# A change to a kernel

A Trainium2 kernel in Tile for eight cores. Each change is traced through the code before it is run; then its result is given, and at the end why.

## The inputs

From the reference program:

~~~python
D_MODEL = 1024
BATCH = 1
SEQ = 1024
DEPTH = 1
SSD_D_INNER = 1024
SSD_HEAD_DIM = 64
SSD_HEADS = SSD_D_INNER // SSD_HEAD_DIM
SSD_GROUPS = 2
SSD_D_STATE = 128
SSD_CONV = 4
SSD_CHUNK = 128
SSD_CONV_DIM = SSD_D_INNER + 2 * SSD_GROUPS * SSD_D_STATE
SSD_NORM_EPS = 1e-5
DA_HEADS = 8
DA_HEAD_DIM = 64
DA_WIDTH = DA_HEADS * 2 * DA_HEAD_DIM
ROPE_THETA = 500000.0
ROPE_DIM = DA_HEAD_DIM // 4
Q_BLOCK = 128
SUBLN_EPS = 1e-5
D_FF = 2816
FFN_CONV = 3
N_BRANCH = 2
NORM_EPS = 1e-6
IN_SPLITS = (
    SSD_D_INNER,
    SSD_D_INNER + SSD_CONV_DIM,
    SSD_D_INNER + SSD_CONV_DIM + SSD_HEADS,
    SSD_D_INNER + SSD_CONV_DIM + SSD_HEADS + DA_WIDTH,
    SSD_D_INNER + SSD_CONV_DIM + SSD_HEADS + 2 * DA_WIDTH,
    SSD_D_INNER + SSD_CONV_DIM + SSD_HEADS + 3 * DA_WIDTH,
)
IN_WIDTH = SSD_D_INNER + SSD_CONV_DIM + SSD_HEADS + 3 * DA_WIDTH + N_BRANCH * D_MODEL
kernel_name = 'hybrid_ssd_diffattn_gated_convffn'
~~~

The reference program's inputs, by name, type and shape, before any split over the cores:

~~~text
x: bfloat16 [1, 1024, 1024]
c: bfloat16 [1, 1024]
w_ada: bfloat16 [1, 1024, 6144]
b_ada: bfloat16 [1, 6144]
pre_norm1_w: bfloat16 [1, 1024]
w_in: bfloat16 [1, 1024, 7696]
conv_ssd_w: bfloat16 [1, 4, 1536]
conv_ssd_b: bfloat16 [1, 1536]
dt_bias: bfloat16 [1, 16]
a_log: bfloat16 [1, 16]
d_skip: bfloat16 [1, 16]
ssd_norm_w: bfloat16 [1, 1024]
w_ssd_o: bfloat16 [1, 1024, 1024]
lambda_q1: bfloat16 [1, 64]
lambda_k1: bfloat16 [1, 64]
lambda_q2: bfloat16 [1, 64]
lambda_k2: bfloat16 [1, 64]
subln_w: bfloat16 [1, 128]
w_attn_o: bfloat16 [1, 1024, 1024]
w_out: bfloat16 [1, 1024, 1024]
post_norm1_w: bfloat16 [1, 1024]
pre_norm2_w: bfloat16 [1, 1024]
w_up: bfloat16 [1, 1024, 5632]
conv_ffn_w: bfloat16 [1, 3, 5632]
conv_ffn_b: bfloat16 [1, 5632]
w_down: bfloat16 [1, 2816, 1024]
post_norm2_w: bfloat16 [1, 1024]
~~~

## The kernel

This version passes the check below.

~~~python
import numpy as np
import ml_dtypes
import concourse.bass as bass
import concourse.tile as tile
from concourse import mybir
AF = mybir.ActivationFunctionType
ALU = mybir.AluOpType
BF = mybir.dt.bfloat16
F32 = mybir.dt.float32
AX = mybir.AxisListType.X
ALL = [list(range(8))]
NEG = -1.0e30
def input_shard_spec():
    return {}
def _const_bf():
    p = np.arange(128)
    ident = np.eye(128)
    u = (p[:, None] <= p[None, :]).astype(np.float32)
    sl = (p[:, None] > p[None, :]).astype(np.float32)
    mq = np.where(p[None, :] > p[:, None], NEG, 0.0)
    mk = np.where(p[:, None] > p[None, :], NEG, 0.0)
    ones = np.ones((128, 128))
    return np.concatenate([ident, u, sl, mq, mk, ones], axis=1).astype(ml_dtypes.bfloat16)
def _const_q():
    p = np.zeros((128, 128))
    for s in range(2):
        for j in range(8):
            p[64 * s + 8 + j, 64 * s + j] = -1.0
            p[64 * s + j, 64 * s + 8 + j] = 1.0
    pos = np.arange(1024, dtype=np.float32)
    inv = np.power(np.float32(500000.0), -np.arange(0, 16, 2, dtype=np.float32) / np.float32(16.0)).astype(np.float32)
    ang = (inv[:, None] * pos[None, :]).astype(np.float32)
    co, si = np.ones((128, 1024)), np.zeros((128, 1024))
    for s in range(2):
        for j in range(2):
            co[64 * s + 8 * j:64 * s + 8 * j + 8] = np.cos(ang)
            si[64 * s + 8 * j:64 * s + 8 * j + 8] = np.sin(ang)
    return np.concatenate([p, co, si], axis=1).astype(ml_dtypes.bfloat16)
def kernel(tc, ins, outs):
    nc = tc.nc
    V, S, G, T, Y = nc.vector, nc.scalar, nc.gpsimd, nc.tensor, nc.sync
    out = outs[0]
    pid = nc.partition_id()
    def dep(inst, on):
        tc.add_manual_dep(
            inst.ins, on.ins.name,
            mybir.DependencyInfo(mybir.DependencyClass.Sync, mybir.DependencyReason.DATA),
            reason="stream")
    chain = []
    def stream(out_ap, in_ap, depth=3):
        i = Y.dma_start(out=out_ap, in_=in_ap)
        if len(chain) >= depth:
            dep(i, chain[-depth])
        chain.append(i)
        return i
    with tc.sbuf_pool(name="c", bufs=1) as cp, tc.sbuf_pool(name="w", bufs=1) as wp, \
            tc.sbuf_pool(name="t", bufs=2) as tp, tc.psum_pool(name="ps", bufs=3) as pp:
        def ps(shape, dt=F32, name="ps"):
            return pp.tile(shape, dt, tag="ps", name=name, bufs=3)
        def ps2(name="S"):
            return pp.tile([128, 1024], F32, tag="S", name=name, bufs=2)
        TAGS = {"qb": ("pT", 4), "qr": ("pT", 4), "b512": ("pT", 4), "jk5": ("jk", 2)}
        def tt(shape, dt, name, bufs=2):
            tag, bufs = TAGS.get(name, (name, bufs))
            return tp.tile(shape, dt, tag=tag, name=name, bufs=bufs)
        R2 = 54 * 1024
        PR = R2
        P2 = PR + 32 * 1024
        HR = P2 + 40 * 1024
        def at(shape, dt, name, off):
            return wp.tile(shape, dt, name=name, offset=off)
        ada1 = at([128, 8, 256], BF, "ada1", 0)
        xt = [at([128, 1024], BF, f"xt{i}", 4096 + 2048 * i) for i in range(8)]
        wbc = at([128, 8, 512], BF, "wbc", 20480)
        wqkv = at([128, 8, 386], BF, "wqkv", 28672)
        wxs = at([128, 8, 128], BF, "wxs", 34880)
        wz = at([128, 8, 128], BF, "wz", 36928)
        wg = at([128, 8, 256], BF, "wg", 38976)
        ada2 = at([128, 8, 512], BF, "ada2", 46 * 1024)
        wso = at([128, 8, 1024], BF, "wso", PR)
        wao = at([128, 8, 1024], BF, "wao", PR + 16384)
        wout = at([128, 8, 1024], BF, "wout", 36 * 1024)
        slots = [4096 * i for i in range(9)] + [P2 + 4096 * i for i in range(10)] + [PR + 4096 * i for i in range(8)]
        slots += [36 * 1024 + 4096 * i for i in range(4)] + [0, 4096]
        wup = [at([128, 8, 256], BF, f"wup{i}", slots[i]) for i in range(22)]
        wdn = [at([128, 2, 1024], BF, f"wdn{i}", slots[22 + i]) for i in range(11)]
        og = at([128, 8, 1024], BF, "og", 16384)
        hTo = at([128, 8, 131], BF, "hTo", 43072)
        dgx = [at([128, 128], BF, f"dg{i}", 45184 + 256 * i) for i in range(7)] + [cp.tile([128, 128], BF, name="dg7")]
        gsend = at([128, 8, 2, 128], BF, "gsend", HR + 16448)
        fT = at([128, 22, 128], BF, "fT", HR + 16448)
        xr = at([128, 1027], BF, "xr", P2)
        xc = at([128, 1024], F32, "xc", P2 + 2080)
        xth = at([128, 1024], BF, "xth", P2 + 6176)
        bsend = at([128, 8, 3, 128], BF, "bsend", P2 + 8224)
        bcx = at([128, 4, 128], F32, "bcx", P2 + 14368)
        dec = at([128, 2, 8, 128], BF, "dec", P2)
        cbm = at([128, 8, 128], BF, "cbm", P2 + 4096)
        pvb = at([128, 8, 128], BF, "pvb", P2 + 6144)
        xdt = at([128, 16, 64], BF, "xdt", P2 + 8192)
        xde = at([128, 16, 64], BF, "xde", P2 + 10240)
        lax = at([128, 8, 2, 64], BF, "lax", P2 + 12288)
        eaT = at([128, 1024], BF, "eaT", P2 + 14336)
        B0 = P2 + 16416
        kT = at([128, 1024], BF, "kT", B0)
        qT = at([128, 1024], BF, "qT", B0 + 2048)
        cq = at([128, 2048], BF, "cq", B0 + 4096)
        va = at([128, 8, 128], BF, "va", B0 + 8192)
        brecv = at([128, 8, 3, 128], BF, "brecv", B0 + 10272)
        sz = at([128, 1024], BF, "sz", B0 + 16416)
        xsT = at([128, 1024], BF, "xsT", B0 + 18464)
        ysend = at([128, 8, 128], BF, "ysend", B0 + 20512)
        hT = at([128, 8, 1027], BF, "hT", HR)
        x1 = at([128, 1024], F32, "x1", HR)
        yn = at([128, 8, 128], BF, "yn", HR + 4096)
        ms_ = at([128, 8, 128], BF, "ms_", HR + 6144)
        mT = at([128, 8, 128], BF, "mT", HR + 8192)
        x1b = at([128, 1024], BF, "x1b", HR + 10240)
        hT2 = at([128, 8, 130], BF, "hT2", HR + 12288)
        x2 = at([128, 1024], BF, "x2", HR + 14368)
        w_ada = ins["w_ada"][0]
        w_in = ins["w_in"][0]
        w_up = ins["w_up"][0]
        xd_ = ins["x"][0]
        def kp(ap):
            return ap.rearrange("(k p) n -> p k n", p=128)
        def r128(v):
            return v.rearrange("(k p) -> k p", p=128)
        t1 = cp.tile([106, 128], BF, name="t1")
        S.dma_start(out=t1[0:8, :], in_=r128(ins["c"][0]))
        xo = cp.tile([128, 1024], BF, name="xo")
        stream(xo[:], xd_[bass.ds(pid * 128, 128), :])
        cb = cp.tile([128, 768], BF, name="cb")
        S.dma_start(out=cb[:], in_=nc.inline_tensor(_const_bf(), name="cbf")[:, :])
        IDN, U, SL, MQ, MK, ONE = [cb[:, 128 * i:128 * i + 128] for i in range(6)]
        S.dma_start(out=t1[16:24, :], in_=r128(ins["pre_norm2_w"][0]))
        S.dma_start(out=t1[8:16, :], in_=r128(ins["pre_norm1_w"][0]))
        S.dma_start(out=t1[24:72, :], in_=r128(ins["b_ada"][0]))
        stream(ada1[:], kp(w_ada[:, bass.ds(pid * 256, 256)]))
        for i in range(8):
            stream(xt[i][:], xd_[128 * i:128 * i + 128, :], 4)
        for j, o in enumerate((2576, 3600)):
            stream(wqkv[:, :, 128 * j:128 * j + 128], kp(w_in[:, bass.ds(pid * 128 + o, 128)]))
        pq_ = cp.tile([128, 128], BF, name="pq_")
        cqd = nc.inline_tensor(_const_q(), name="cqd")
        Y.dma_start(out=pq_[:], in_=cqd[:, 0:128])
        stream(cq[:], cqd[:, 128:2176])
        stream(wqkv[:, :, 256:384], kp(w_in[:, bass.ds(pid * 128 + 4624, 128)]))
        stream(wqkv[:, :, 384:386], kp(w_in[:, bass.ds(pid * 2 + 2560, 2)]))
        stream(wbc[:], kp(w_in[:, 2048:2560]))
        stream(wxs[:], kp(w_in[:, bass.ds(pid * 128 + 1024, 128)]))
        stream(ada2[:], kp(w_ada[:, bass.ds(pid * 512 + 2048, 512)]))
        stream(wz[:], kp(w_in[:, bass.ds(pid * 128, 128)]))
        for j, o in enumerate((5648, 6672)):
            stream(wg[:, :, 128 * j:128 * j + 128], kp(w_in[:, bass.ds(pid * 128 + o, 128)]))
        def ld(w, n, depth=2):
            for q in range(4):
                stream(w[:, 2 * q:2 * q + 2, :], kp(ins[n][0][256 * q:256 * q + 256, :]), depth)
        def ld_up(i, depth=2):
            o = 256 * (i // 2) + 2816 * (i % 2)
            stream(wup[i][:], kp(w_up[:, o:o + 256]), depth)
        def ld_dn(i):
            stream(wdn[i][:], kp(ins["w_down"][0][256 * i:256 * i + 256, :]))
        ld(wso, "w_ssd_o")
        ld(wao, "w_attn_o")
        nhalf = cp.tile([128, 8], F32, name="nhalf")
        V.memset(nhalf[:], -0.5)
        def rsqrt(dst, src, scale, eps, name):
            n = src.shape[-1]
            tmp = tt([128, n], F32, "rs" + name)
            V.tensor_scalar(tmp[:], src, scale, eps, ALU.mult, ALU.add)
            G.tensor_tensor(dst, tmp[:], nhalf[:, 0:n], ALU.pow)
        pc = ps([128, 8], BF)
        T.transpose(pc[:], t1[0:8, :], IDN[0:8, 0:8])
        ct = cp.tile([128, 8], F32, name="ct")
        V.tensor_copy(ct[:], pc[:])
        cth = cp.tile([128, 8], F32, name="cth")
        S.activation(cth[:], ct[:], AF.Tanh, scale=0.5)
        csl = cp.tile([128, 8], BF, name="csl")
        V.scalar_tensor_tensor(csl[:], cth[:], 1.0, ct[:], ALU.add, ALU.mult)
        def modvec(wt, nb, name, extra=None):
            nt = nb + (extra is not None)
            ms = cp.tile([128, nt], F32, name="ms" + name)
            if extra is not None:
                extra(ms[:, nb:nt])
            pm = ps([128, nb])
            for j in range(nb):
                for k in range(8):
                    T.matmul(pm[:, j:j + 1], lhsT=wt[:, k, 128 * j:128 * j + 128], rhs=csl[:, k:k + 1], start=k == 0, stop=k == 7)
            V.tensor_scalar(ms[:, 0:nb], pm[:], 0.5, None, ALU.mult)
            mg = cp.tile([128, 8, nt], F32, name="mg" + name)
            with tc.collective(replica_groups=ALL, shared_outs=[mg[:]], sems=1) as cc:
                inc = cc.remote_dma_broadcast_einops(mg[:], ms[:], remote_sem=cc.sems[0], repeat="R p f -> S p R f")
                cc.wait_inc(cc.sems[0], inc, acquire=[mg[:]])
            return mg
        def own_scale(dst):
            ssx = cp.tile([128, 1], F32, name="ssx")
            jk = tt([128, 1024], BF, "jk")
            S.activation(jk[:], xo[:], AF.Square, accum_out=ssx[:])
            rsqrt(dst, ssx[:], 1.0 / 1024, 1e-6, "x")
        m1 = modvec(ada1, 2, "1", own_scale)
        pt0 = ps([128, 72], BF)
        T.transpose(pt0[:], t1[0:72, :], IDN[0:72, 0:72])
        PT0 = cp.tile([128, 72], F32, name="PT0")
        V.tensor_copy(PT0[:], pt0[:])
        wu = ps([128, 512])
        for _ in range(12):
            T.matmul(wu[:], lhsT=IDN, rhs=cb[:, 0:512], start=True, stop=True)
        V.memset(hT[:, :, 0:3], 0.0)
        sh1 = cp.tile([128, 8], F32, name="sh1")
        A1 = cp.tile([128, 8], F32, name="A1")
        for j in range(4):
            first_dg = V.tensor_scalar(dgx[j][:], IDN, m1[:, j, 2:3], None, ALU.mult)
        V.tensor_tensor(sh1[:].rearrange("p (r j) -> p r j", j=2), m1[:, 0:4, 0:2], PT0[:, 24:32].rearrange("p (r j) -> p r j", j=2), ALU.add)
        V.tensor_tensor(A1[:].rearrange("p (r j) -> p r j", j=2), m1[:, 4:8, 0:2], PT0[:, 32:40].rearrange("p (r j) -> p r j", j=2), ALU.add)
        V.scalar_tensor_tensor(A1[:], A1[:], 1.0, PT0[:, 8:16], ALU.add, ALU.mult)
        for j in range(4, 8):
            V.tensor_scalar(dgx[j][:], IDN, m1[:, j, 2:3], None, ALU.mult)
        for g in range(2):
            for k in range(8):
                if k % 4 == 0:
                    big = ps2()
                px = big[:, 512 * (k % 2):512 * (k % 2) + 512] if k % 4 < 2 else ps([128, 512])
                for i in range(4):
                    T.matmul(px[:, 128 * i:128 * i + 128], lhsT=xt[4 * g + i][:, 128 * k:128 * k + 128], rhs=dgx[4 * g + i][:], start=True, stop=True)
                dst = hT[:, k, 3 + 512 * g:3 + 512 * g + 512]
                if k % 2 == 0:
                    S.activation(dst, px[:, 0:512], AF.Identity, bias=sh1[:, k:k + 1], scale=A1[:, k:k + 1])
                else:
                    V.tensor_scalar(dst, px[:, 0:512], A1[:, k:k + 1], sh1[:, k:k + 1], ALU.mult, ALU.add)
        def rows(dst, src):
            dep(G.dma_start(out=dst, in_=src), first_dg)
        rows(t1[72:76, :], r128(ins["conv_ssd_b"][0, 1024:1536]))
        for j in range(4):
            rows(t1[76 + 4 * j:80 + 4 * j, :], r128(ins["conv_ssd_w"][0, j, 1024:1536]))
        rows(t1[92:93, :], ins["conv_ssd_b"][:, bass.ds(pid * 128, 128)])
        rows(t1[93:97, :], ins["conv_ssd_w"][0, :, bass.ds(pid * 128, 128)])
        rows(t1[97:105, :], r128(ins["ssd_norm_w"][0]))
        rows(t1[105:106, :], ins["subln_w"][:, :])
        lamv = cp.tile([128, 4, 64], BF, name="lamv")
        for j, n in enumerate(("lambda_q1", "lambda_k1", "lambda_q2", "lambda_k2")):
            rows(lamv[:, j, :], ins[n][0, :].partition_broadcast(128))
        dtv = cp.tile([128, 2, 2], BF, name="dtv")
        rows(dtv[:, 0, :], ins["dt_bias"][0, bass.ds(pid * 2, 2)].partition_broadcast(128))
        rows(dtv[:, 1, :], ins["a_log"][0, bass.ds(pid * 2, 2)].partition_broadcast(128))
        dsk = cp.tile([128, 1], BF, name="dsk")
        for h in range(2):
            rows(dsk[64 * h:64 * h + 64, :], ins["d_skip"][0, bass.ds(pid * 2 + h, 1)].partition_broadcast(64))
        pn_w = cp.tile([16, 128], BF, name="pn_w")
        rows(pn_w[0:8, :], r128(ins["post_norm1_w"][0]))
        rows(pn_w[8:16, :], r128(ins["post_norm2_w"][0]))
        t2 = cp.tile([88, 128], BF, name="t2")
        t3 = cp.tile([88, 128], BF, name="t3")
        for j in range(2):
            rows(t2[44 * j:44 * j + 44, :], r128(ins["conv_ffn_w"][0, j]))
        rows(t3[0:44, :], r128(ins["conv_ffn_w"][0, 2]))
        rows(t3[44:88, :], r128(ins["conv_ffn_b"][0]))
        pt = ps([128, 106], BF)
        T.transpose(pt[:], t1[:], IDN[0:106, 0:106])
        PT1 = cp.tile([128, 106], F32, name="PT1")
        V.tensor_copy(PT1[:], pt[:])
        hw = cp.tile([128, 25], F32, name="hw")
        V.tensor_scalar(hw[:], PT1[:, 72:97], 0.5, None, ALU.mult)
        def qk_proj(j, g):
            p_ = ps2()
            for k in range(8):
                T.matmul(p_[:, 0:512], lhsT=wqkv[:, k, 128 * j:128 * j + 128], rhs=hT[:, k, 3 + 512 * g:515 + 512 * g], start=k == 0, stop=k == 7)
            qb = tt([128, 512], BF, "qb")
            S.activation(qb[:], p_[:, 0:512], AF.Copy, scale=0.125 if j == 0 else 1.0)
            return qb
        def qk_rot(j, g, qb):
            dst = (qT, kT)[j]
            sl_ = slice(512 * g, 512 * g + 512)
            p2_ = ps([128, 512])
            T.matmul(p2_[:], lhsT=pq_[:], rhs=qb[:], start=True, stop=True)
            qr = tt([128, 512], BF, "qr")
            V.tensor_tensor(qr[:], p2_[:], cq[:, 1024 + 512 * g:1536 + 512 * g], ALU.mult)
            V.tensor_tensor(dst[:, sl_], qb[:], cq[:, sl_], ALU.mult)
            V.tensor_tensor(dst[:, sl_], dst[:, sl_], qr[:], ALU.add)
        dtr = cp.tile([128, 8, 2], F32, name="dtr")
        def v_tiles(i0, n):
            p_ = ps([128, 3, 130])
            for i in range(n):
                for k in range(8):
                    t0 = 3 + 128 * (i0 + i)
                    T.matmul(p_[:, i, :], lhsT=hT[:, k, t0:t0 + 128], rhs=wqkv[:, k, 256:386], start=k == 0, stop=k == 7)
            S.copy(va[:, i0:i0 + n, :], p_[:, 0:n, 0:128])
            V.tensor_copy(dtr[:, i0:i0 + n, :], p_[:, 0:n, 128:130])
        V.memset(xr[:, 0:3], 0.0)
        def xs_half(g):
            px = ps([128, 512])
            for k in range(8):
                T.matmul(px[:], lhsT=wxs[:, k, :], rhs=hT[:, k, 3 + 512 * g:515 + 512 * g], start=k == 0, stop=k == 7)
            S.copy(xr[:, 3 + 512 * g:515 + 512 * g], px[:])
            S.activation(xc[:, 512 * g:512 * g + 512], px[:], AF.Identity, bias=hw[:, 20:21], scale=hw[:, 24:25])
        def a2a(dst, src):
            with tc.collective(replica_groups=ALL, shared_outs=[dst], sems=1) as cc:
                inc = cc.remote_dma_broadcast_einops(dst, src, remote_sem=cc.sems[0], rearrange="R p S f -> S p R f")
                cc.wait_inc(cc.sems[0], inc, acquire=[dst])
        q0 = qk_proj(0, 0)
        k0 = qk_proj(1, 0)
        qk_rot(0, 0, q0)
        q1 = qk_proj(0, 1)
        qk_rot(1, 0, k0)
        k1 = qk_proj(1, 1)
        qk_rot(0, 1, q1)
        v_tiles(0, 3)
        qk_rot(1, 1, k1)
        V.tensor_copy(hTo[:], hT[:, :, bass.ds(pid * 128, 131)])
        for b2 in range(2):
            pb = ps([128, 2, 131])
            for j in range(2):
                b = 2 * b2 + j
                for k in range(8):
                    T.matmul(pb[:, j, :], lhsT=wbc[:, k, 128 * b:128 * b + 128], rhs=hTo[:, k, :], start=k == 0, stop=k == 7)
            for j in range(2):
                b = 2 * b2 + j
                S.activation(bcx[:, b, :], pb[:, j, 3:131], AF.Identity, bias=hw[:, b:b + 1], scale=hw[:, 16 + b:17 + b])
                for tap in range(3):
                    V.scalar_tensor_tensor(bcx[:, b, :], pb[:, j, tap:tap + 128], hw[:, 4 + 4 * tap + b:5 + 4 * tap + b], bcx[:, b, :], ALU.mult, ALU.add)
        bct = cp.tile([128, 4, 128], BF, name="bct")
        S.activation(bct[:], bcx[:], AF.Tanh)
        bcs = cp.tile([128, 4, 128], BF, name="bcs")
        V.scalar_tensor_tensor(bcs[:].rearrange("p a b -> p (a b)"), bct[:].rearrange("p a b -> p (a b)"), 1.0, bcx[:].rearrange("p a b -> p (a b)"), ALU.add, ALU.mult)
        pbt = ps([128, 2, 128], BF)
        for g in range(2):
            T.transpose(pbt[:, g, :], bcs[:, g, :], IDN)
        for g in range(2):
            for j in range(2):
                V.tensor_copy(bsend[:, 4 * g:4 * g + 4, j, :], bcs[:, g + 2 * j, :].unsqueeze(1).to_broadcast([128, 4, 128]))
            S.copy(bsend[:, 4 * g:4 * g + 4, 2, :], pbt[:, g, :].unsqueeze(1).to_broadcast([128, 4, 128]))
        a2a(brecv[:].rearrange("p r a b -> p r (a b)"), bsend[:].rearrange("p r a b -> p r (a b)"))
        xs_half(0)
        v_tiles(3, 3)
        v_tiles(6, 2)
        xs_half(1)
        m2_ = modvec(ada2, 4, "2")
        for i in range(9):
            ld_up(i)
        lj = cp.tile([128, 64], F32, name="lj")
        ls = cp.tile([128, 2], F32, name="ls")
        for j in range(2):
            V.scalar_tensor_tensor(lj[:], lamv[:, 2 * j, :], 1.0, lamv[:, 2 * j + 1, :], ALU.mult, ALU.mult, accum_out=ls[:, j:j + 1])
        le = cp.tile([128, 2], F32, name="le")
        S.activation(le[:], ls[:], AF.Exp)
        lamc = cp.tile([128, 2], F32, name="lamc")
        V.memset(lamc[:, 0:1], 1.0)
        V.scalar_tensor_tensor(lamc[:, 1:2], le[:, 1:2], -0.2, le[:, 0:1], ALU.add, ALU.subtract)
        av = cp.tile([128, 2], F32, name="av")
        S.activation(av[:], dtv[:, 1, :], AF.Exp)
        sub8 = cp.tile([128, 1], F32, name="sub8")
        V.tensor_scalar(sub8[:], PT1[:, 105:106], 0.8, None, ALU.mult)
        asend = cp.tile([128, 8, 128], BF, name="asend")
        att = {}
        def sA(i):
            cols = 128 * (i + 1)
            pS = [ps2(), ps2()]
            for lo in range(0, cols, 512):
                hi = min(cols, lo + 512)
                for s in range(2):
                    T.matmul(pS[s][:, lo:hi], lhsT=qT[64 * s:64 * s + 64, 128 * i:128 * i + 128], rhs=kT[64 * s:64 * s + 64, lo:hi], start=True, stop=hi != cols)
            for s in range(2):
                T.matmul(pS[s][:, cols - 128:cols], lhsT=IDN, rhs=MQ, start=False, stop=True)
            nm = tt([128, 2], F32, "nm")
            sm = tt([128, 2], F32, "sm")
            pr = [tt([128, 1024], BF, "P", 4) for _ in range(2)]
            for s in range(2):
                V.reduce_max(nm[:, s:s + 1], pS[s][:, 0:cols], axis=AX, negate=True)
                S.activation(pr[s][:, 0:cols], pS[s][:, 0:cols], AF.Exp, bias=nm[:, s:s + 1], accum_out=sm[:, s:s + 1])
            rc = tt([128, 2], F32, "rc")
            V.reciprocal(rc[:], sm[:])
            V.tensor_tensor(rc[:], rc[:], lamc[:], ALU.mult)
            dg = tt([128, 2, 128], BF, "dga")
            for s in range(2):
                V.tensor_scalar(dg[:, s, :], IDN, rc[:, s:s + 1], None, ALU.mult)
            att[i] = (pr, dg)
        def sC(i):
            pr, dg = att[i]
            if i % 4 == 3:
                att["o"] = pp.tile([128, 4, 128], F32, tag="o", name="po", bufs=1)
            po = att["o"]
            pbs = []
            for b0 in range(0, i + 1, 4):
                nb = min(4, i + 1 - b0)
                pt_ = ps([128, 4, 128])
                for j in range(b0, b0 + nb):
                    for s in range(2):
                        T.matmul(pt_[:, j - b0, :], lhsT=pr[s][:, 128 * j:128 * j + 128], rhs=dg[:, s, :], start=s == 0, stop=s == 1)
                pb_ = tt([128, 4, 128], BF, "pT", 4)
                if b0:
                    V.tensor_copy(pb_[:, 0:nb, :], pt_[:, 0:nb, :])
                else:
                    S.copy(pb_[:, 0:nb, :], pt_[:, 0:nb, :])
                pbs.append((b0, nb, pb_))
            for b0, nb, pb_ in pbs:
                for j in range(b0, b0 + nb):
                    T.matmul(po[:, i % 4, :], lhsT=pb_[:, j - b0, :], rhs=va[:, j, :], start=j == 0, stop=j == i)
            att[i] = po
            oq = tt([128, 128], BF, "oq")
            so = tt([128, 1], F32, "so")
            S.activation(oq[:], po[:, i % 4, :], AF.Square, accum_out=so[:])
            ro = tt([128, 1], F32, "ro")
            rsqrt(ro[:], so[:], 1.0 / 128, 1e-5, "o")
            obb = tt([128, 128], BF, "obb")
            V.tensor_scalar(obb[:], po[:, i % 4, :], ro[:], None, ALU.mult)
            att[i] = obb
        def sD(i):
            pt2 = ps([128, 128], BF)
            T.transpose(pt2[:], att[i][:], IDN)
            V.tensor_scalar(asend[:, i, :], pt2[:], sub8[:], None, ALU.mult)
        dt = cp.tile([128, 8, 2], F32, name="dt")
        la = cp.tile([128, 8, 2], F32, name="la")
        de = cp.tile([128, 2, 8, 2], F32, name="de")
        pv = [cp.tile([128, 128], F32, name=f"pv{j}") for j in range(2)]
        dD = cp.tile([128, 128], BF, name="dD")
        dskf = cp.tile([128, 1], F32, name="dskf")
        yrecv = cp.tile([128, 8, 128], BF, name="yrecv")
        grecv = cp.tile([128, 8, 2, 128], BF, name="grecv")
        GB = cp.tile([128, 2, 1024], BF, name="GB")
        CF = cp.tile([128, 4, 44], F32, name="CF")
        A2 = cp.tile([128, 8], F32, name="A2")
        mod2 = cp.tile([128, 32], F32, name="mod2")
        sh2 = mod2[:, 8:16]
        def f_dt():
            dtb = dtv[:, 0, :].unsqueeze(1).to_broadcast([128, 8, 2])
            V.tensor_tensor(dt[:], dtr[:], dtb, ALU.add)
            S.activation(dt[:], dt[:], AF.Softplus)
            V.scalar_tensor_tensor(la[:], dt[:], -1.0, av[:].unsqueeze(1).to_broadcast([128, 8, 2]), ALU.mult, ALU.mult)
            lab = cp.tile([128, 8, 2], BF, name="lab")
            V.tensor_copy(lab[:], la[:])
            pd = ps([128, 32])
            labf = lab[:].rearrange("p c h -> p (c h)")
            T.matmul(pd[:, 0:16], lhsT=SL, rhs=labf, start=True, stop=True)
            T.matmul(pd[:, 16:32], lhsT=ONE, rhs=labf, start=True, stop=True)
            S.activation(de[:].rearrange("p a c h -> p (a c h)"), pd[:], AF.Exp)
            att["lab"] = lab
        def f_conv():
            for tap in range(3):
                V.scalar_tensor_tensor(xc[:], xr[:, tap:tap + 1024], hw[:, 21 + tap:22 + tap], xc[:], ALU.mult, ALU.add)
            S.activation(xth[:], xc[:], AF.Tanh)
            V.scalar_tensor_tensor(xsT[:], xth[:], 1.0, xc[:], ALU.add, ALU.mult)
            V.tensor_copy(dskf[:], dsk[:])
            V.tensor_scalar(dD[:], IDN, dskf[:], None, ALU.mult)
        def f_z(g):
            pz = ps([128, 512])
            for k in range(8):
                T.matmul(pz[:], lhsT=wz[:, k, :], rhs=hT[:, k, 3 + 512 * g:515 + 512 * g], start=k == 0, stop=k == 7)
            zt = tt([128, 512], F32, "f512", 3)
            S.activation(zt[:], pz[:], AF.Tanh, scale=0.5)
            V.scalar_tensor_tensor(sz[:, 512 * g:512 * g + 512], zt[:], 1.0, pz[:], ALU.add, ALU.mult)
        def f_ea():
            V.tensor_copy(lax[:], att["lab"][:].unsqueeze(3).to_broadcast([128, 8, 2, 64]))
            for g in range(2):
                pe = ps([128, 512])
                for c in range(4):
                    T.matmul(pe[:, 128 * c:128 * c + 128], lhsT=lax[:, 4 * g + c].rearrange("p h d -> p (h d)"), rhs=U, start=True, stop=True)
                S.activation(eaT[:, 512 * g:512 * g + 512], pe[:], AF.Exp)
        def f_dec(h):
            for g in range(2):
                pe = ps([128, 4, 128])
                for c in range(4):
                    am = tt([128, 128], BF, "am", 4)
                    G.tensor_scalar(am[:], SL, la[:, 4 * g + c, h:h + 1], None, ALU.mult)
                    T.matmul(pe[:, c, :], lhsT=am[:], rhs=U, start=True, stop=True)
                S.activation(dec[:, h, 4 * g:4 * g + 4, :], pe[:], AF.Exp)
        def f_xt():
            pxt = ps([128, 8, 128], BF)
            for c in range(8):
                T.transpose(pxt[:, c, :], xsT[:, 128 * c:128 * c + 128], IDN)
            V.tensor_tensor(xdt[:], pxt[:].rearrange("p c (h d) -> p (c h) d", h=2), dt[:].rearrange("p c h -> p (c h)").unsqueeze(2).to_broadcast([128, 16, 64]), ALU.mult)
            V.tensor_tensor(xde[:], xdt[:], de[:, 0].rearrange("p c h -> p (c h)").unsqueeze(2).to_broadcast([128, 16, 64]), ALU.mult)
        def f_cb():
            for g in range(2):
                pcb = ps([128, 4, 128])
                for c in range(4):
                    T.matmul(pcb[:, c, :], lhsT=brecv[:, 4 * g + c, 0, :], rhs=brecv[:, 4 * g + c, 1, :], start=True, stop=True)
                V.tensor_tensor(cbm[:, 4 * g:4 * g + 4, :], pcb[:], U.unsqueeze(1).to_broadcast([128, 4, 128]), ALU.mult)
        def f_wt():
            for h in range(2):
                V.tensor_tensor(dec[:, h], cbm[:], dec[:, h], ALU.mult)
        def f_state():
            V.memset(pvb[:, 0, :], 0.0)
            for g in range(2):
                pst = ps([128, 4, 128])
                for c in range(4):
                    cc_ = 4 * g + c
                    if cc_ == 7:
                        continue
                    T.matmul(pst[:, c, :], lhsT=brecv[:, cc_, 2, :], rhs=xde[:, 2 * cc_:2 * cc_ + 2, :].rearrange("p h d -> p (h d)"), start=True, stop=True)
                for c in range(4):
                    cc_ = 4 * g + c
                    if cc_ == 7:
                        continue
                    new, old = pv[(cc_ + 1) % 2], pv[cc_ % 2]
                    if cc_ == 0:
                        V.tensor_copy(new[:], pst[:, c, :])
                    else:
                        for h in range(2):
                            V.scalar_tensor_tensor(new[:, 64 * h:64 * h + 64], old[:, 64 * h:64 * h + 64], de[:, 1, cc_, h:h + 1], pst[:, c, 64 * h:64 * h + 64], ALU.mult, ALU.add)
                    G.tensor_copy(pvb[:, cc_ + 1, :], new[:])
        def f_y(g):
            p1 = ps([128, 512])
            p2 = ps([128, 512])
            T.matmul(p1[:], lhsT=dD[:], rhs=xsT[:, 512 * g:512 * g + 512], start=True, stop=False)
            for c in range(4):
                cc_ = 4 * g + c
                for h in range(2):
                    T.matmul(p1[64 * h:64 * h + 64, 128 * c:128 * c + 128], lhsT=xdt[:, 2 * cc_ + h, :], rhs=dec[:, h, cc_, :], start=False, stop=c == 3)
                T.matmul(p2[:, 128 * c:128 * c + 128], lhsT=pvb[:, cc_, :], rhs=brecv[:, cc_, 1, :], start=True, stop=True)
            ya = tt([128, 512], F32, "f512", 3)
            V.tensor_tensor(ya[:], p2[:], eaT[:, 512 * g:512 * g + 512], ALU.mult)
            V.tensor_tensor(ya[:], ya[:], p1[:], ALU.add)
            V.scalar_tensor_tensor(ysend[:, 4 * g:4 * g + 4, :].rearrange("p a b -> p (a b)"), ya[:], 0.5, sz[:, 512 * g:512 * g + 512], ALU.mult, ALU.mult)
            if g == 1:
                a2a(yrecv[:], ysend[:])
        def f_gate(a, g):
            pg = ps([128, 512])
            for k in range(8):
                T.matmul(pg[:], lhsT=wg[:, k, 128 * a:128 * a + 128], rhs=hT[:, k, 3 + 512 * g:515 + 512 * g], start=k == 0, stop=k == 7)
            S.activation(gsend[:, 4 * g:4 * g + 4, a, :], pg[:].rearrange("p (r t) -> p r t", r=4), AF.Tanh, scale=0.5)
            if a == 1 and g == 1:
                a2a(grecv[:].rearrange("p r a t -> p r (a t)"), gsend[:].rearrange("p r a t -> p r (a t)"))
                V.tensor_scalar(grecv[:], grecv[:], 0.5, 0.5, ALU.mult, ALU.add)
        def f_gb():
            m2 = m2_[:].rearrange("p r j -> p (r j)")
            V.tensor_tensor(mod2[:], m2, PT1[:, 40:72], ALU.add)
            V.scalar_tensor_tensor(A2[:], mod2[:, 16:24], 1.0, PT1[:, 16:24], ALU.add, ALU.mult)
            ppn = ps([128, 16], BF)
            T.transpose(ppn[:], pn_w[:], IDN[0:16, 0:16])
            g12 = cp.tile([128, 16], BF, name="g12")
            V.scalar_tensor_tensor(g12[:, 0:8], mod2[:, 0:8], 32.0, ppn[:, 0:8], ALU.mult, ALU.mult)
            V.scalar_tensor_tensor(g12[:, 8:16], mod2[:, 24:32], 32.0, ppn[:, 8:16], ALU.mult, ALU.mult)
            pgr = ps([16, 128], BF)
            T.transpose(pgr[:], g12[:], IDN)
            gr = cp.tile([16, 128], BF, name="gr")
            V.tensor_copy(gr[:], pgr[:])
            for a in range(2):
                for hf in range(2):
                    pgb = ps([128, 512])
                    for c in range(4):
                        j = 8 * a + 4 * hf + c
                        T.matmul(pgb[:, 128 * c:128 * c + 128], lhsT=IDN[0:16, j:j + 1].to_broadcast([16, 128]), rhs=gr[:], start=True, stop=True)
                    S.copy(GB[:, a, 512 * hf:512 * hf + 512], pgb[:])
            for j, t_ in enumerate((t2, t3)):
                pcf = ps([128, 88], BF)
                T.transpose(pcf[:], t_[:], IDN[0:88, 0:88])
                V.tensor_copy(CF[:, 2 * j:2 * j + 2, :].rearrange("p a b -> p (a b)"), pcf[:])
        def f_yn():
            y2 = tt([128, 8, 128], BF, "jk")
            V.tensor_tensor(y2[:], yrecv[:], yrecv[:], ALU.mult)
            pss = ps([128, 2])
            for g in range(2):
                for r in range(4):
                    T.matmul(pss[:, g:g + 1], lhsT=y2[:, 4 * g + r, :], rhs=ONE[:, 0:1], start=r == 0, stop=r == 3)
            yrs = tt([128, 2], F32, "yrs")
            rsqrt(yrs[:], pss[:], 1.0 / 512, 1e-5, "y")
            dgy = tt([128, 2, 128], BF, "dga")
            py = ps([128, 2, 128])
            for g in range(2):
                V.tensor_scalar(dgy[:, g, :], IDN, yrs[:, g:g + 1], None, ALU.mult)
                T.matmul(py[:, g, :], lhsT=ONE, rhs=dgy[:, g, :], start=True, stop=True)
            for r in range(8):
                V.scalar_tensor_tensor(yn[:, r, :], yrecv[:, r, :], PT1[:, 97 + r:98 + r], py[:, r // 4, :], ALU.mult, ALU.mult)
        def f_so(hf):
            pz = ps([128, 4, 128])
            for c in range(4):
                for r in range(8):
                    T.matmul(pz[:, c, :], lhsT=wso[:, r, 512 * hf + 128 * c:512 * hf + 128 * c + 128], rhs=yn[:, r, :], start=r == 0, stop=r == 7)
            V.tensor_tensor(ms_[:, 4 * hf:4 * hf + 4, :], pz[:], grecv[:, 4 * hf:4 * hf + 4, 0, :], ALU.mult)
        def f_early():
            for i in range(9, 13):
                ld_up(i)
        def f_wout():
            ld(wout, "w_out")
        fill = [
            lambda: f_z(0), f_ea, lambda: f_z(1), lambda: f_dec(0), lambda: f_gate(0, 0), lambda: f_dec(1),
            f_xt, lambda: f_gate(0, 1), f_cb, lambda: f_gate(1, 0), f_wt, f_state, lambda: f_gate(1, 1), f_wout,
            lambda: f_y(0), lambda: f_y(1), f_early, f_gb, f_yn, lambda: f_so(0), lambda: f_so(1)]
        n_fill = [0]
        def more(n):
            for _ in range(n):
                if n_fill[0] < len(fill):
                    fill[n_fill[0]]()
                    n_fill[0] += 1
        E_ = mybir.EngineType
        with tc.manual_schedule(engines={E_.PE, E_.Activation, E_.DVE}):
            f_dt()
            f_conv()
            order = list(range(7, -1, -1))
            for x_, i in enumerate(order):
                sA(i)
                more(1)
                if x_ >= 2:
                    sD(order[x_ - 2])
                if x_ >= 1:
                    sC(order[x_ - 1])
                more(1)
            sD(1)
            sC(0)
            sD(0)
        arecv = cp.tile([128, 8, 128], BF, name="arecv")
        a2a(arecv[:], asend[:])
        more(len(fill))
        pm = ps2()
        first = None
        for hf in range(2):
            p_a = ps([128, 4, 128])
            for c in range(4):
                for r in range(8):
                    i = T.matmul(p_a[:, c, :], lhsT=wao[:, r, 512 * hf + 128 * c:512 * hf + 128 * c + 128], rhs=arecv[:, r, :], start=r == 0, stop=r == 7)
                    first = first or i
            mb = tt([128, 4, 128], BF, "b512")
            gsl = slice(4 * hf, 4 * hf + 4)
            V.tensor_tensor(mb[:], p_a[:], grecv[:, gsl, 1, :], ALU.mult)
            V.tensor_tensor(mT[:, gsl, :], mb[:], ms_[:, gsl, :], ALU.add)
            for r in range(4 * hf, 4 * hf + 4):
                for h2 in range(2):
                    T.matmul(pm[:, 512 * h2:512 * h2 + 512], lhsT=mT[:, r, :], rhs=wout[:, r, 512 * h2:512 * h2 + 512], start=r == 0, stop=r == 7)
        for i in range(13, 19):
            ld_up(i, 3)
            if i == 13:
                dep(chain[-1], first)
        for i in range(19, 22):
            ld_up(i, 3)
        for i in range(9):
            ld_dn(i)
        def row_rsqrt(halves, name):
            st = tt([128, 2], F32, "st" + name)
            for hf in range(2):
                jk = tt([128, 512], BF, "jk5")
                S.activation(jk[:], halves[hf], AF.Square, accum_out=st[:, hf:hf + 1])
            sm = tt([128, 1], F32, "sm" + name)
            V.tensor_scalar(sm[:], st[:, 0:1], st[:, 1:2], 1024e-6, ALU.add, ALU.add)
            r = tt([128, 1], F32, "r" + name)
            G.tensor_tensor(r[:], sm[:], nhalf[:, 0:1], ALU.pow)
            return r
        rm = row_rsqrt([pm[:, 0:512], pm[:, 512:1024]], "m")
        xas = []
        for hf in range(2):
            xa = tt([128, 512], F32, "f512", 3)
            V.tensor_tensor(xa[:], pm[:, 512 * hf:512 * hf + 512], GB[:, 0, 512 * hf:512 * hf + 512], ALU.mult)
            xas.append(xa)
        for hf in range(2):
            sl_ = slice(512 * hf, 512 * hf + 512)
            V.scalar_tensor_tensor(x1b[:, sl_], xas[hf][:], rm[:], xo[:, sl_], ALU.mult, ALU.add)
        st2 = tt([128, 2], F32, "sth")
        for hf in range(2):
            jk = tt([128, 512], BF, "jk5")
            S.activation(jk[:], x1b[:, 512 * hf:512 * hf + 512], AF.Square, accum_out=st2[:, hf:hf + 1])
        sm2 = tt([128, 1], F32, "smh")
        V.tensor_scalar(sm2[:], st2[:, 0:1], st2[:, 1:2], 1024e-6, ALU.add, ALU.add)
        r2 = tt([128, 1], F32, "rh")
        G.tensor_tensor(r2[:], sm2[:], nhalf[:, 0:1], ALU.pow)
        dg2 = cp.tile([128, 128], BF, name="dg2")
        V.tensor_scalar(dg2[:], IDN, r2[:], 32.0, ALU.mult, ALU.mult)
        for hf in range(2):
            ph = ps([128, 4, 128])
            for c in range(4):
                k = 4 * hf + c
                T.matmul(ph[:, c, :], lhsT=x1b[:, 128 * k:128 * k + 128], rhs=dg2[:], start=True, stop=True)
            for c in range(4):
                k = 4 * hf + c
                if c % 2 == 0:
                    S.activation(hT2[:, k, 2:130], ph[:, c, :], AF.Identity, bias=sh2[:, k:k + 1], scale=A2[:, k:k + 1])
                else:
                    V.tensor_scalar(hT2[:, k, 2:130], ph[:, c, :], A2[:, k:k + 1], sh2[:, k:k + 1], ALU.mult, ALU.add)
        for hf in range(2):
            sl_ = slice(512 * hf, 512 * hf + 512)
            V.scalar_tensor_tensor(x1[:, sl_], xas[hf][:], rm[:], xo[:, sl_], ALU.mult, ALU.add)
        hs = cp.tile([128, 8, 2], BF, name="hs")
        V.tensor_copy(hs[:], hT2[:, :, 128:130])
        hal = cp.tile([128, 9, 16], BF, name="hal")
        V.memset(hal[:, 0, :], 0.0)
        hsf = hs[:].rearrange("p k t -> p (k t)")
        with tc.collective(replica_groups=ALL, shared_outs=[hal[:, 1:9, :]], sems=1) as cc:
            inc = cc.remote_dma_broadcast_einops(hal[:, 1:9, :], hsf, remote_sem=cc.sems[0], repeat="R p f -> S p R f")
            cc.wait_inc(cc.sems[0], inc, acquire=[hal[:, 1:9, :]])
        pdn = ps2()
        pus = {}
        def up(b):
            pu = pus[b] = ps([128, 2, 130])
            for a in range(2):
                wt = wup[2 * (b // 2) + a]
                for k in range(8):
                    T.matmul(pu[:, a, 2:130], lhsT=wt[:, k, 128 * (b % 2):128 * (b % 2) + 128], rhs=hT2[:, k, 2:130], start=k == 0, stop=k == 7)
        def up_halo(b):
            pu = pus[b]
            for a in range(2):
                wt = wup[2 * (b // 2) + a]
                for k in range(8):
                    T.matmul(pu[:, a, 0:2], lhsT=wt[:, k, 128 * (b % 2):128 * (b % 2) + 128], rhs=hT2[:, k, 0:2], start=k == 0, stop=k == 7)
        def up_all(b):
            pu = pus[b] = ps([128, 2, 130])
            for a in range(2):
                wt = wup[2 * (b // 2) + a]
                for k in range(8):
                    T.matmul(pu[:, a, :], lhsT=wt[:, k, 128 * (b % 2):128 * (b % 2) + 128], rhs=hT2[:, k, :], start=k == 0, stop=k == 7)
        def conv(b):
            pu = pus[b]
            cv = tt([128, 2, 128], F32, "cv", 3)
            for a in range(2):
                n = 22 * a + b
                S.activation(cv[:, a, :], pu[:, a, 2:130], AF.Identity, bias=CF[:, 3, n:n + 1], scale=CF[:, 2, n:n + 1])
                V.scalar_tensor_tensor(cv[:, a, :], pu[:, a, 1:129], CF[:, 1, n:n + 1], cv[:, a, :], ALU.mult, ALU.add)
                V.scalar_tensor_tensor(cv[:, a, :], pu[:, a, 0:128], CF[:, 0, n:n + 1], cv[:, a, :], ALU.mult, ALU.add)
            ge = tt([128, 128], F32, "ge", 3)
            S.activation(ge[:], cv[:, 0, :], AF.Gelu_apprx_tanh)
            G.tensor_tensor(fT[:, b, :], ge[:], cv[:, 1, :], ALU.mult)
        def down(b):
            for hf in range(2):
                T.matmul(pdn[:, 512 * hf:512 * hf + 512], lhsT=fT[:, b, :], rhs=wdn[b // 2][:, b % 2, 512 * hf:512 * hf + 512], start=b == 0, stop=b == 21)
        for b in range(3):
            up(b)
        V.tensor_copy(hT2[:, :, 0:2], hal[:, bass.ds(pid, 1), :].rearrange("p o (k t) -> p (o k) t", k=8))
        for b in range(3):
            up_halo(b)
            conv(b)
        ld_dn(9)
        ld_dn(10)
        for b in range(3, 22):
            up_all(b)
            conv(b)
            down(b - 3)
        for b in range(19, 22):
            down(b)
        rf = row_rsqrt([pdn[:, 0:512], pdn[:, 512:1024]], "f")
        xas = []
        for hf in range(2):
            xa = tt([128, 512], F32, "f512", 3)
            V.tensor_tensor(xa[:], pdn[:, 512 * hf:512 * hf + 512], GB[:, 1, 512 * hf:512 * hf + 512], ALU.mult)
            xas.append(xa)
        for hf in range(2):
            sl_ = slice(512 * hf, 512 * hf + 512)
            V.scalar_tensor_tensor(x2[:, sl_], xas[hf][:], rf[:], x1[:, sl_], ALU.mult, ALU.add)
        with tc.collective(replica_groups=ALL, shared_outs=[og[:]], sems=1) as cc:
            inc = cc.remote_dma_broadcast_einops(og[:], x2[:], remote_sem=cc.sems[0], repeat="R p f -> S p R f")
            cc.wait_inc(cc.sems[0], inc, acquire=[og[:]])
        Y.dma_start(out=out[0].rearrange("(r p) f -> p r f", p=128), in_=og[:])
~~~

## The check

Each version is built for the chip and then run in the instruction-level simulator with its race detector on. The run must end, and the outputs must be finite and agree with the reference within bounds. A version can fail by a data race, a semaphore race, a deadlock, NaN or inf, wrong values, a read of memory that it has not written, or a refusal by the build. The simulator fills memory that was never written with NaN and refuses most reads of bytes that still belong to an earlier tile. Tile gives a tile its slot at its first write; tiles of one tag take their slots in the order in which the code first writes them, while other ready work may be reordered; a deadlock over slots is found when the kernel is built.

## Change 1, to the kernel above

~~~diff
--- before.py
+++ after.py
@@ -97,9 +97,9 @@
         dec = at([128, 2, 8, 128], BF, "dec", P2)
         cbm = at([128, 8, 128], BF, "cbm", P2 + 4096)
         pvb = at([128, 8, 128], BF, "pvb", P2 + 6144)
+        laU = at([128, 8, 2, 128], BF, "laU", P2 + 8192)
         xdt = at([128, 16, 64], BF, "xdt", P2 + 8192)
         xde = at([128, 16, 64], BF, "xde", P2 + 10240)
-        lax = at([128, 8, 2, 64], BF, "lax", P2 + 12288)
         eaT = at([128, 1024], BF, "eaT", P2 + 14336)
         B0 = P2 + 16416
         kT = at([128, 1024], BF, "kT", B0)
@@ -352,7 +352,7 @@
         V.tensor_scalar(sub8[:], PT1[:, 105:106], 0.8, None, ALU.mult)
         asend = cp.tile([128, 8, 128], BF, name="asend")
         att = {}
-        def sA(i):
+        def a1(i):
             cols = 128 * (i + 1)
             pS = [ps2(), ps2()]
             for lo in range(0, cols, 512):
@@ -362,23 +362,29 @@
             for s in range(2):
                 T.matmul(pS[s][:, cols - 128:cols], lhsT=IDN, rhs=MQ, start=False, stop=True)
             nm = tt([128, 2], F32, "nm")
+            att["S", i] = (pS, nm)
+        def a2max(i, s):
+            pS, nm = att["S", i]
+            V.reduce_max(nm[:, s:s + 1], pS[s][:, 0:128 * (i + 1)], axis=AX, negate=True)
+        def a2exp(i):
+            pS, nm = att["S", i]
+            cols = 128 * (i + 1)
             sm = tt([128, 2], F32, "sm")
             pr = [tt([128, 1024], BF, "P", 4) for _ in range(2)]
             for s in range(2):
-                V.reduce_max(nm[:, s:s + 1], pS[s][:, 0:cols], axis=AX, negate=True)
                 S.activation(pr[s][:, 0:cols], pS[s][:, 0:cols], AF.Exp, bias=nm[:, s:s + 1], accum_out=sm[:, s:s + 1])
+            att["P", i] = (pr, sm)
+        def a3(i):
+            pr, sm = att["P", i]
             rc = tt([128, 2], F32, "rc")
             V.reciprocal(rc[:], sm[:])
             V.tensor_tensor(rc[:], rc[:], lamc[:], ALU.mult)
             dg = tt([128, 2, 128], BF, "dga")
             for s in range(2):
                 V.tensor_scalar(dg[:, s, :], IDN, rc[:, s:s + 1], None, ALU.mult)
-            att[i] = (pr, dg)
-        def sC(i):
-            pr, dg = att[i]
-            if i % 4 == 3:
-                att["o"] = pp.tile([128, 4, 128], F32, tag="o", name="po", bufs=1)
-            po = att["o"]
+            att["P", i] = (pr, dg)
+        def c1(i):
+            pr, dg = att["P", i]
             pbs = []
             for b0 in range(0, i + 1, 4):
                 nb = min(4, i + 1 - b0)
@@ -387,27 +393,33 @@
                     for s in range(2):
                         T.matmul(pt_[:, j - b0, :], lhsT=pr[s][:, 128 * j:128 * j + 128], rhs=dg[:, s, :], start=s == 0, stop=s == 1)
                 pb_ = tt([128, 4, 128], BF, "pT", 4)
-                if b0:
-                    V.tensor_copy(pb_[:, 0:nb, :], pt_[:, 0:nb, :])
-                else:
-                    S.copy(pb_[:, 0:nb, :], pt_[:, 0:nb, :])
+                S.copy(pb_[:, 0:nb, :], pt_[:, 0:nb, :])
                 pbs.append((b0, nb, pb_))
-            for b0, nb, pb_ in pbs:
+            att["T", i] = pbs
+        def c2(i):
+            if i % 4 == 3:
+                att["o"] = pp.tile([128, 4, 128], F32, tag="o", name="po", bufs=1)
+            po = att["o"]
+            for b0, nb, pb_ in att["T", i]:
                 for j in range(b0, b0 + nb):
                     T.matmul(po[:, i % 4, :], lhsT=pb_[:, j - b0, :], rhs=va[:, j, :], start=j == 0, stop=j == i)
-            att[i] = po
             oq = tt([128, 128], BF, "oq")
             so = tt([128, 1], F32, "so")
             S.activation(oq[:], po[:, i % 4, :], AF.Square, accum_out=so[:])
+            att["O", i] = (po, so)
+        def c3(i):
+            po, so = att["O", i]
             ro = tt([128, 1], F32, "ro")
             rsqrt(ro[:], so[:], 1.0 / 128, 1e-5, "o")
+            att["R", i] = ro
+        def c4(i):
             obb = tt([128, 128], BF, "obb")
-            V.tensor_scalar(obb[:], po[:, i % 4, :], ro[:], None, ALU.mult)
-            att[i] = obb
-        def sD(i):
+            V.tensor_scalar(obb[:], att["O", i][0][:, i % 4, :], att["R", i][:], None, ALU.mult)
+            att["B", i] = obb
+        def d1(i):
             pt2 = ps([128, 128], BF)
-            T.transpose(pt2[:], att[i][:], IDN)
-            V.tensor_scalar(asend[:, i, :], pt2[:], sub8[:], None, ALU.mult)
+            T.transpose(pt2[:], att["B", i][:], IDN)
+            S.activation(asend[:, i, :], pt2[:], AF.Copy, scale=sub8[:])
         dt = cp.tile([128, 8, 2], F32, name="dt")
         la = cp.tile([128, 8, 2], F32, name="la")
         de = cp.tile([128, 2, 8, 2], F32, name="de")
@@ -421,22 +433,25 @@
         A2 = cp.tile([128, 8], F32, name="A2")
         mod2 = cp.tile([128, 32], F32, name="mod2")
         sh2 = mod2[:, 8:16]
-        def f_dt():
+        def f_dt1():
             dtb = dtv[:, 0, :].unsqueeze(1).to_broadcast([128, 8, 2])
             V.tensor_tensor(dt[:], dtr[:], dtb, ALU.add)
             S.activation(dt[:], dt[:], AF.Softplus)
+        def f_conv():
+            for tap in range(3):
+                V.scalar_tensor_tensor(xc[:], xr[:, tap:tap + 1024], hw[:, 21 + tap:22 + tap], xc[:], ALU.mult, ALU.add)
+        lab = cp.tile([128, 8, 2], BF, name="lab")
+        def f_dt2():
             V.scalar_tensor_tensor(la[:], dt[:], -1.0, av[:].unsqueeze(1).to_broadcast([128, 8, 2]), ALU.mult, ALU.mult)
-            lab = cp.tile([128, 8, 2], BF, name="lab")
             V.tensor_copy(lab[:], la[:])
+            V.tensor_tensor(laU[:], U.unsqueeze(1).unsqueeze(1).to_broadcast([128, 8, 2, 128]), lab[:].unsqueeze(3).to_broadcast([128, 8, 2, 128]), ALU.mult)
+        def f_pd():
             pd = ps([128, 32])
             labf = lab[:].rearrange("p c h -> p (c h)")
             T.matmul(pd[:, 0:16], lhsT=SL, rhs=labf, start=True, stop=True)
             T.matmul(pd[:, 16:32], lhsT=ONE, rhs=labf, start=True, stop=True)
             S.activation(de[:].rearrange("p a c h -> p (a c h)"), pd[:], AF.Exp)
-            att["lab"] = lab
-        def f_conv():
-            for tap in range(3):
-                V.scalar_tensor_tensor(xc[:], xr[:, tap:tap + 1024], hw[:, 21 + tap:22 + tap], xc[:], ALU.mult, ALU.add)
+        def f_xs2():
             S.activation(xth[:], xc[:], AF.Tanh)
             V.scalar_tensor_tensor(xsT[:], xth[:], 1.0, xc[:], ALU.add, ALU.mult)
             V.tensor_copy(dskf[:], dsk[:])
@@ -449,19 +464,15 @@
             S.activation(zt[:], pz[:], AF.Tanh, scale=0.5)
             V.scalar_tensor_tensor(sz[:, 512 * g:512 * g + 512], zt[:], 1.0, pz[:], ALU.add, ALU.mult)
         def f_ea():
-            V.tensor_copy(lax[:], att["lab"][:].unsqueeze(3).to_broadcast([128, 8, 2, 64]))
             for g in range(2):
-                pe = ps([128, 512])
-                for c in range(4):
-                    T.matmul(pe[:, 128 * c:128 * c + 128], lhsT=lax[:, 4 * g + c].rearrange("p h d -> p (h d)"), rhs=U, start=True, stop=True)
-                S.activation(eaT[:, 512 * g:512 * g + 512], pe[:], AF.Exp)
+                pe = ps([128, 4, 128])
+                for h in range(2):
+                    T.matmul(pe[64 * h:64 * h + 64, :, :], lhsT=ONE[:, 0:64], rhs=laU[:, 4 * g:4 * g + 4, h, :], start=True, stop=True)
+                S.activation(eaT[:, 512 * g:512 * g + 512].rearrange("p (c t) -> p c t", c=4), pe[:], AF.Exp)
         def f_dec(h):
             for g in range(2):
                 pe = ps([128, 4, 128])
-                for c in range(4):
-                    am = tt([128, 128], BF, "am", 4)
-                    G.tensor_scalar(am[:], SL, la[:, 4 * g + c, h:h + 1], None, ALU.mult)
-                    T.matmul(pe[:, c, :], lhsT=am[:], rhs=U, start=True, stop=True)
+                T.matmul(pe[:], lhsT=SL, rhs=laU[:, 4 * g:4 * g + 4, h, :], start=True, stop=True)
                 S.activation(dec[:, h, 4 * g:4 * g + 4, :], pe[:], AF.Exp)
         def f_xt():
             pxt = ps([128, 8, 128], BF)
@@ -572,35 +583,48 @@
                 ld_up(i)
         def f_wout():
             ld(wout, "w_out")
-        fill = [
-            lambda: f_z(0), f_ea, lambda: f_z(1), lambda: f_dec(0), lambda: f_gate(0, 0), lambda: f_dec(1),
-            f_xt, lambda: f_gate(0, 1), f_cb, lambda: f_gate(1, 0), f_wt, f_state, lambda: f_gate(1, 1), f_wout,
-            lambda: f_y(0), lambda: f_y(1), f_early, f_gb, f_yn, lambda: f_so(0), lambda: f_so(1)]
-        n_fill = [0]
-        def more(n):
-            for _ in range(n):
-                if n_fill[0] < len(fill):
-                    fill[n_fill[0]]()
-                    n_fill[0] += 1
+        order = list(range(7, -1, -1))
+        fx = [[lambda: f_z(0)], [f_pd, f_ea, lambda: f_dec(0)], [lambda: f_dec(1), f_xt], [f_cb], [f_wt, f_state],
+              [lambda: f_y(0)], [lambda: f_y(1)], [f_early]]
+        fy = [[lambda: f_z(1)], [lambda: f_gate(0, 0)], [lambda: f_gate(0, 1)], [lambda: f_gate(1, 0)], [lambda: f_gate(1, 1), f_wout],
+              [f_gb], [], []]
         E_ = mybir.EngineType
         with tc.manual_schedule(engines={E_.PE, E_.Activation, E_.DVE}):
-            f_dt()
+            f_dt1()
             f_conv()
-            order = list(range(7, -1, -1))
-            for x_, i in enumerate(order):
-                sA(i)
-                more(1)
-                if x_ >= 2:
-                    sD(order[x_ - 2])
-                if x_ >= 1:
-                    sC(order[x_ - 1])
-                more(1)
-            sD(1)
-            sC(0)
-            sD(0)
+            f_dt2()
+            f_xs2()
+            for t_ in range(10):
+                cur = order[t_] if t_ < 8 else None
+                p1_ = order[t_ - 1] if 1 <= t_ < 9 else None
+                p2_ = order[t_ - 2] if t_ >= 2 else None
+                if cur is not None:
+                    a1(cur)
+                if p2_ is not None:
+                    c4(p2_)
+                    d1(p2_)
+                if p1_ is not None:
+                    c1(p1_)
+                if cur is not None:
+                    a2max(cur, 0)
+                    a2max(cur, 1)
+                    a2exp(cur)
+                    for f in fx[t_]:
+                        f()
+                if p1_ is not None:
+                    c2(p1_)
+                if cur is not None:
+                    a3(cur)
+                if p1_ is not None:
+                    c3(p1_)
+                if cur is not None:
+                    for f in fy[t_]:
+                        f()
         arecv = cp.tile([128, 8, 128], BF, name="arecv")
         a2a(arecv[:], asend[:])
-        more(len(fill))
+        f_yn()
+        f_so(0)
+        f_so(1)
         pm = ps2()
         first = None
         for hf in range(2):
~~~

### Trace

1. Hunks, in order.
   - `laU` [128, 8, 2, 128] BF is placed at `P2 + 8192`, and `lax` is dropped.
   - `sA` is split into `a1`, `a2max`, `a2exp` and `a3` (tags S, nm, sm, P, rc, dga).
   - `sC` and `sD` become `c1` to `c4` and `d1` (tags ps, pT, o, oq, so, ro, rso, obb). The `pT` copies all go to ScalarE, and the `asend` write becomes a ScalarE Copy.
   - `f_dt` and `f_conv` become `f_dt1`, `f_conv`, `f_dt2`, `f_pd` and `f_xs2`. `lab` is allocated outside, and `f_dt2` writes `laU`.
   - `f_ea` and `f_dec` read `laU` directly, and the `am` tiles go.
   - `fill` and `more` are replaced by `fx`, `fy` and a ten-trip loop. `f_yn` and `f_so` follow `a2a(arecv...)`.

2. Byte ranges relative to P2.
   - `laU` is 8*2*128*2 = 4096 bytes: 8192..12288.
   - `xdt` is 16*64*2 = 2048 bytes: 8192..10240. `xde` is 10240..12288.
   - `eaT` is 14336..16384.
   - `xr` is 1027*2 = 2054 bytes: 0..2054. `xc` is 4096 bytes: 2080..6176.
   - `xth` is 1024*2 = 2048 bytes: 6176..8224.
   - `bsend` is 8*3*128*2 = 6144 bytes: 8224..14368. `bcx` is 14368..16416.
   - So `laU` meets `bsend`, `xdt`, `xde` and also the last 32 bytes of `xth`, 8192..8224.

3. `laU` against `bsend`: does anything still use `bsend` at the first write of `laU`? Its last reader is the remote send in `a2a(brecv..., bsend...)`, traced before the attention block. It waits on none of the new instructions, so `laU` can take those bytes when the send has ended. Closed.

4. `laU` against `xdt` and `xde`: `f_xt` first writes `xdt` on VectorE. In `fx[1]` and `fx[2]` the readers of `laU` are `f_ea`, `f_dec(0)` and `f_dec(1)`, and `f_xt` comes directly after `f_dec(1)`. The first writes of `xdt` and `xde` therefore follow the last read of `laU` in the code, and waiting for that read points backwards. Closed.

5. `laU` against `xth`: which is first written earlier? The prologue is `f_dt1()`, `f_conv()`, `f_dt2()`, `f_xs2()`. `f_dt2` ends with `V.tensor_tensor(laU[:], U..., lab..., ALU.mult)`. Only then does `f_xs2` run `S.activation(xth[:], xc[:], AF.Tanh)`, which is the sole write of `xth`. So `laU` takes 8192..12288 first, and `xth` must claim 8192..8224 while `laU` is live.

6. When may `xth` have those bytes? A tile is given back once all its accessors are done. The accessors of `laU` are the `f_dt2` write, two matmuls per g in `f_ea`, and one per g in `f_dec(0)` and in `f_dec(1)`. The last is in `fx[2]`, at trip t_ = 2. So the Tanh into `xth` needs the matmuls of `f_dec(1)` to have completed.

7. Can PE reach `f_dec(1)` without that Tanh? The block is `tc.manual_schedule(engines={E_.PE, E_.Activation, E_.DVE})`, which holds these three engines to the code's order.
   - ScalarE: Softplus in `f_dt1`, then Tanh on `xth`, then at t_ = 0 the two Exp of `a2exp(7)`, then Tanh in `f_z(0)`. Everything behind the Tanh is stuck with it.
   - VectorE: after `laU` comes `V.scalar_tensor_tensor(xsT[:], xth[:], ...)`, which reads `xth`. `a2max(7, 0)` and `a3(7)` stand behind it.
   - PE: `a1(7)` can run, filling both S slots. The `f_z(0)` and `f_z(1)` matmuls can take ps slots. At t_ = 1, `a1(6)` needs two S slots from `pS` of trip 7. They are released only after `a2max(7)` and `a2exp(7)`, and both are blocked.
   So PE stops at `a1(6)`, before `f_pd`, `f_ea` and `f_dec`. The cycle is: `xth` Tanh → release of `laU` → `f_dec(1)` matmul → `a1(6)` S slots → `a2exp(7)` → `xth` Tanh.

8. Could the Tanh go ahead of the `laU` write and break the cycle? They sit on different engines, but tiles take bytes at first write in the code's order, and `laU` is written first. Even if `xth` had been granted early, the old order (`f_conv` with its Tanh before `lax`) is not what stands here. In the earlier version `lax` was at 12288..14336, disjoint from `xth`, and `am` lived in the pool, so no such edge existed. The cycle stands.

9. The other places, briefly.
   - Tag o: `c2(3)` runs at t_ = 5 and takes the slot of trips 7..4. The last reader of that tile, `c4(4)`, is also at t_ = 5 but earlier in the body. That order is fine.
   - Tag P with four slots: `a2exp(cur)` writes two, and `c1` of the previous trip reads two and precedes it. Fine.
   - Tag dga with two slots: `a3(cur)` follows `c1(p1_)`. Fine.
   - `d1` uses a [128, 1] scale into a ScalarE Copy from PSUM to SBUF, which is a legal place for that engine.
   - `f_ea` writes output partitions 0..63 and 64..127, which are different quadrants. The Trainium skill's PSUM page says the `first_mm` clear covers only the quadrants written, so both halves survive. Each matmul has 4*128 = 512 columns, exactly one bank.
   - `f_dec` swaps operands: sum over p of SL[p, j]*U[p, t]*la[p] is the same product as before.
   - `lab` is written in `f_dt2` before `f_pd` reads it. `f_yn` writes `yn` after `a2a(yrecv...)` in `f_y(1)` and before `f_so` reads it.

10. Weighing: one fault was found. The 32-byte overlap of `laU` with `xth`, with `laU` first written ahead of `xth` and read after it, closes a ring of waits on PE, ScalarE and VectorE. It does not depend on timing, because the three engines keep the code's order. A stale read of `laU` would need `xth` to be given its bytes while `laU` is still live, which slot handling does not grant. The forecast is a deadlock over slots, found when the kernel is built.

Verdict before the run: it deadlocks (chance of passing: 4 in 100).

### Result

The version deadlocked.

~~~text
concourse.bass_interp.DeadlockException: Deadlock detected!
Tile S_812 (needed by I-814, InstMatmult from kernel.py::361) is waiting for a slot of tag 'S' (without tag= or offset=, a tile's tag is its name) of pool 'ps' (bufs=2); all of that tag's slots are held by S_766, S_767.
Tile xth_178 (needed by I-762, InstActivation from kernel.py::455) is waiting for a slot of tag 'offset=94240 bytes=2048 bufs=1 align_bytes=32' of pool 'w' (bufs=1); live tiles on the bytes of that tag's free slots: laU_184.
Tile wout_130 (needed by I-1168, InstDMACopy from kernel.py::51) is waiting for a slot of tag 'offset=36864 bytes=16384 bufs=1 align_bytes=32' of pool 'w' (bufs=1); live tiles on the bytes of that tag's free slots: wg_126.
If the tiles on a line above must be live at the same time, raise bufs= for their tag or give some of them another tag.
If tiles on the same bytes must be live at the same time, give one of them other bytes, for example with offset= or a larger ring window.
Core 0, ins I-763, InstTensorScalarPtr from kernel.py::456 deadlocked waiting for instruction I-762, InstActivation from kernel.py::455 to complete in instruction I-763
Core 0, ins I-764, InstTensorCopy from kernel.py::457 deadlocked waiting for instruction I-763, InstTensorScalarPtr from kernel.py::456 to start in instruction I-764
Core 0, ins I-765, InstTensorScalarPtr from kernel.py::458 deadlocked waiting for instruction I-764, InstTensorCopy from kernel.py::457 to complete in instruction I-765
Core 0, ins I-775, InstTensorReduce from kernel.py::368 deadlocked waiting for instruction I-765, InstTensorScalarPtr from kernel.py::458 to start in instruction I-775
Core 0, ins I-776, InstTensorReduce from kernel.py::368 deadlocked waiting for instruction I-775, InstTensorReduce from kernel.py::368 to start in instruction I-776
Core 0, ins I-780, InstActivation from kernel.py::375 deadlocked waiting for instruction I-775, InstTensorReduce from kernel.py::368 to complete in instruction I-780
[cut]
~~~

## Trying a fix

Steps 5 to 8 found this: `xth_178` at offset 94240, 2048 bytes, waits for live `laU_184`, and `S_812` waits behind it. `laU` needs 4096 bytes clear of `xth`; `P2 + 10240` meets only `bsend`, finished earlier, and `xde`, written later.

~~~diff
--- before.py
+++ after.py
@@ -98,5 +98,5 @@
         cbm = at([128, 8, 128], BF, "cbm", P2 + 4096)
         pvb = at([128, 8, 128], BF, "pvb", P2 + 6144)
-        laU = at([128, 8, 2, 128], BF, "laU", P2 + 8192)
+        laU = at([128, 8, 2, 128], BF, "laU", P2 + 10240)
         xdt = at([128, 16, 64], BF, "xdt", P2 + 8192)
         xde = at([128, 16, 64], BF, "xde", P2 + 10240)
~~~

`laU` now covers `P2 + 10240` to `P2 + 14336`, past the end of `xth` at 8224 and ending where `eaT` starts. `xde` is first written after `f_dec(1)`, so its wait points backwards, and no space is added. The Tanh can then run and free VectorE and the S slots. What remains is a second fault hidden behind the deadlock, such as in the rewritten decay products or the ScalarE Copy with a tensor scale; both look sound. Chance of passing: 88 in 100.

The patched version passed the check.

The pass confirms that the cycle is gone and the rewritten schedule builds and computes within bounds; it was not run on a chip. "meets only `bsend`" and `xde` is false: `laU` also shares bytes with `wup11` and `wup12`, loaded later in `f_early`. The patch cures the fault and gives up nothing of the change; `xde` still waits for `f_dec(1)`. Running `f_xs2` before `f_dt2` would be another mend, untested.

## Why change 1 failed

The deciding rule, from the settled behaviour of Tile, is that tiles placed on shared bytes keep their first writes in program order, each waiting for the last use of the earlier tile. Before the change `lax` lay at `P2 + 12288`, clear of `xth`, so no such wait existed. The build stops while the instructions are being ordered, so no program exists and nothing reaches a chip.

The trace in hindsight. Steps 5 to 7 decided it, and they hold. The message confirms the two slot waits and the stalled VectorE and ScalarE instructions. Its third slot wait, of `wout` for `wg`, follows from the same cycle: `wg` is last read in `f_gate(1, 1)`, which stands behind `a1(6)` on PE. The list of neighbours in step 2 left out `wup11`, at `P2 + 8192` to `P2 + 12288`; its load in `f_early` comes after the last read of `laU` and has no part in the cycle. That `laU` stays live for the `f_dec(1)` matmuls, and that these stand behind `a1(6)` on PE, is read from the code. Step 8 applied first-write order to tiles at different offsets, which the live `laU` in the message bears out. The slot and PSUM claims of step 9 were not reached by the failing run; the patched version keeps those lines and passes, which tests them together and none alone.

To carry over. When a new tile is put at a fixed offset, add offset and size in bytes for every neighbour, even for a 32-byte overlap. Under a fixed engine order, check that the later tile's first write does not stand, directly or through other waits, ahead of the last use of the tile that was written first on those bytes.
